# A change to a kernel

A Trainium2 kernel in Tile. Each change is traced through the code before it is run; then its result is given, and at the end why.

## The inputs

From the reference program:

~~~python
D_MODEL = 1024
BATCH = 1
SEQ = 1024
DEPTH = 1
DEC_BATCH = 8
DEC_SEQ = 8
PAST_LEN = 8192
PAGE_SIZE = 128
MIX_WIDTH = D_MODEL
W_A = MIX_WIDTH // 4
W_B = MIX_WIDTH // 4
W_C = MIX_WIDTH // 4
W_D = MIX_WIDTH - W_A - W_B - W_C
CONV_W = 4
RG_HEADS = 4
RG_HD = W_A // RG_HEADS
RG_C = 8.0
SSD_HEAD_DIM = 64
SSD_HEADS = W_B // SSD_HEAD_DIM
SSD_GROUPS = 2
SSD_STATE = 64
SSD_CHUNK = 64
SSD_BC = SSD_GROUPS * SSD_STATE
SSD_CONV_CH = W_B + 2 * SSD_BC
GDN_HEAD_DIM = 64
GDN_HEADS = W_C // GDN_HEAD_DIM
GDN_CHUNK = 64
GDN_CONV_CH = 3 * W_C
S5_GROUP = 16
S5_GROUPS = W_D // S5_GROUP
S5_STATE = 64
ALPHA = (2.0 * DEPTH) ** 0.25
BETA_OUT = (8.0 * DEPTH) ** -0.25
IN_SPLITS = (W_A, W_A,
             SSD_CONV_CH, SSD_HEADS, W_B,
             GDN_CONV_CH, GDN_HEADS, GDN_HEADS, W_C,
             W_D, W_D)
IN_COLS = sum(IN_SPLITS)
kernel_name = "hybrid_rglru_ssd_gdn_s5_step"
F32 = jnp.float32
_first_inputs = setup_inputs
_narrow_inputs = setup_inputs
~~~

The reference program's inputs, by name, type and shape:

~~~text
x_prompt: float32 [1, 1024, 1024]
x_sample: float32 [8, 8, 1024]
cache_rglru_conv: float32 [1, 8, 3, 256]
state_rglru: float32 [1, 8, 256]
cache_ssd_conv: float32 [1, 8, 3, 512]
state_ssd: float32 [1, 8, 4, 64, 64]
cache_gdn_conv: float32 [1, 8, 3, 768]
state_gdn: float32 [1, 8, 4, 64, 64]
state_s5_re: float32 [1, 8, 16, 64]
state_s5_im: float32 [1, 8, 16, 64]
w_in: float32 [1, 1024, 2828]
w_out: float32 [1, 1024, 1024]
ln_g: float32 [1, 1024]
ln_b: float32 [1, 1024]
rg_conv_w: float32 [1, 4, 256]
rg_conv_b: float32 [1, 256]
rg_gate_a_w: float32 [1, 4, 64, 64]
rg_gate_a_b: float32 [1, 256]
rg_gate_x_w: float32 [1, 4, 64, 64]
rg_gate_x_b: float32 [1, 256]
rg_lambda: float32 [1, 256]
ssd_conv_w: float32 [1, 4, 512]
ssd_conv_b: float32 [1, 512]
ssd_dt_bias: float32 [1, 4]
ssd_a_log: float32 [1, 4]
ssd_d: float32 [1, 4]
ssd_norm_w: float32 [1, 256]
gdn_conv_w: float32 [1, 4, 768]
gdn_conv_b: float32 [1, 768]
gdn_dt_bias: float32 [1, 4]
gdn_a_log: float32 [1, 4]
gdn_norm_w: float32 [1, 64]
s5_lambda_re: float32 [1, 16, 64]
s5_lambda_im: float32 [1, 16, 64]
s5_log_dt: float32 [1, 16]
s5_b_re: float32 [1, 16, 64, 16]
s5_b_im: float32 [1, 16, 64, 16]
s5_c_re: float32 [1, 16, 16, 64]
s5_c_im: float32 [1, 16, 16, 64]
s5_d: float32 [1, 256]
s5_glu_w: float32 [1, 256, 256]
s5_glu_b: float32 [1, 256]
~~~

## The kernel

This version passes the check below. Parts that the changes do not touch are left out, as marked.

~~~python
import math
from contextlib import ExitStack
import concourse.bass as bass
import concourse.tile as tile
from concourse import mybir
from concourse._compat import with_exitstack
F32 = mybir.dt.float32
F32R = mybir.dt.float32r
F16 = mybir.dt.float16
BF = mybir.dt.bfloat16
I32 = mybir.dt.int32
AF = mybir.ActivationFunctionType
OP = mybir.AluOpType
AX = mybir.AxisListType.X
PS = bass.MemoryType.PSUM
DR = bass.MemoryType.DRAM
P = 128
NP = 1024
NS = 64
T = NP + NS
CL = NP + 88
SW = CL + 3
NB = 8
ALPHA = 2.0 ** 0.25
BLOCKS = ((0, 320), (320, 704), (704, 1088))
C_AX, C_AG, C_XBC, C_DT, C_BG, C_QKV, C_BD, C_CG, C_DU, C_DG = (
    0, 256, 512, 1024, 1028, 1284, 2052, 2060, 2316, 2572)
def seqs(ap):
    return ap.rearrange("p (b e) -> p b e", e=11)
def toks(ap):
    return ap.rearrange("p (b e) -> p b e", e=8)
@with_exitstack
def hybrid_step(ctx, tc, I, O, dbg=None):
# ... lines 34 to 37 left out
    V = nc.vector
    G = nc.gpsimd
    tt, ts, stt = V.tensor_tensor, V.tensor_scalar, V.scalar_tensor_tensor
    I = {k: v[0] if k not in ("x_prompt", "x_sample") else v for k, v in I.items()}
    con = ctx.enter_context(tc.tile_pool(name="con", bufs=1))
    xp = ctx.enter_context(tc.tile_pool(name="xp", bufs=1))
    wp = ctx.enter_context(tc.tile_pool(name="wp", bufs=4))
    sm = ctx.enter_context(tc.tile_pool(name="sm", bufs=8))
    bp = ctx.enter_context(tc.tile_pool(name="bp", bufs=2))
    cs = ctx.enter_context(tc.tile_pool(name="cs", bufs=6))
    cc = ctx.enter_context(tc.tile_pool(name="cc", bufs=2))
    dp_ = tc.tile_pool(name="dp", bufs=11, reuse_waits="tile")
    dp = dp_.__enter__()
    pg = ctx.enter_context(tc.tile_pool(name="pg", bufs=2, space=PS))
    pm = ctx.enter_context(tc.tile_pool(name="pm", bufs=3, space=PS))
    dr = ctx.enter_context(tc.tile_pool(name="dr", bufs=1, space=DR))
    uid = [0]
    def nm(s):
        uid[0] += 1
        return f"{s}_{uid[0]}"
    def const(shape, dt=F32, name="c"):
        n = nm(name)
        return con.tile(shape, dt, name=n, tag=n)
    def early(shape, dt=F32, name="c"):
        n = nm(name)
        return dp.tile(shape, dt, name=n, tag=n, bufs=1)
    def strip(pool, dt=F32, name="s"):
        return pool.tile([P, SW], dt, name=nm(name), tag="s")
    def tmp(name="t", dt=F32):
        return bp.tile([P, 256], dt, name=nm(name), tag="t")
    def small(shape, dt=F32, name="m"):
        n = 4 * math.prod(shape[1:])
        return sm.tile(shape, dt, name=nm(name), tag="m%d" % n, bufs={144: 5, 72: 1, 64: 4, 48: 2}.get(n, 8))
    banks = {"b": 2, "i": 3, "s": 1}
    turn = [0]
    def bank(name="p", tag="b"):
        if tag == "e":
            tag = "bisibi"[turn[0] % 6]
            turn[0] += 1
        return pm.tile([P, 512], F32, name=nm(name), tag=tag, bufs=banks[tag])
    def run(g):
        for _ in g:
            pass
    def merge(*streams):
        live = [[g, 0.0, w] for g, w in streams]
        while live:
            e = min(live, key=lambda e: e[1] / e[2])
            try:
                c = next(e[0])
                e[1] += c
                yield c
            except StopIteration:
                live.remove(e)
    def dump(name, ap):
        if dbg is not None and name in dbg:
            nc.sync.dma_start(dbg[name], ap)
    def bc(ap, n):
        return ap.unsqueeze(2).to_broadcast([ap.shape[0], ap.shape[1], n])
    def row(a):
        return a.rearrange("(o d) -> o d", o=1)
    xs2 = I["x_sample"].rearrange("b j d -> (b j) d")
    xp2 = I["x_prompt"][0]
    def load_x(i, x):
        n = NS if i == 0 else P
        nc.sync.dma_start(x[:n, :1024], xs2 if i == 0 else xp2[P * (i - 1):P * i])
        return x, n
    w_in = I["w_in"].rearrange("(k p) e -> p k e", p=P)
    lo_eng = [V]
    def load_w(parts, kn=4, pool=None):
        n = sum(b - a for a, b in parts)
        his, los = [], []
        if pool is not None:
            kp = 8 if 8 * n <= SW else 4
            big = [[strip(pool, F32R, name=nm_)[:, :kp * n].rearrange("p (k n) -> p k n", k=kp) for _ in range(8 // kp)] for nm_ in ("wh", "wl")]
        for k0 in range(0, 8, kn):
            wr = wp.tile([P, 536], F32, name=nm("wr"), tag="wr", bufs=2)
# ... lines 114 to 118 left out
            if pool is None:
                hv_, lv = (wp.tile([P, 536], F32R, name=nm(t), tag=t)[:, :kn * n].rearrange("p (k n) -> p k n", k=kn) for t in ("wh", "wl"))
# ... lines 121 to 139 left out
    def add_rows(key, src, n, w):
        rows[key] = at[0]
        G.dma_start(prm[at[0]:at[0] + n, :w], src)
        at[0] += n
# ... lines 144 to 162 left out
    xh = xp.tile([P, 8, T], F32R, name="xh", tag="xh")
    xl = xp.tile([P, 8, T], F32R, name="xl", tag="xl")
    def x_tile(i):
        x, n = load_x(i, strip(cs, name="x"))
        c0 = 0 if i == 0 else NS + P * (i - 1)
        for q in range(2):
            px = bank("px", "e")
            pv = px.rearrange("p (k t) -> p k t", k=4)
            for k in range(4):
                kk = 4 * q + k
                tr(pv[:, k, :n], x[:n, kk * P:(kk + 1) * P], idf[:n, :n])
            act(xh[:, 4 * q:4 * q + 4, c0:c0 + n], pv[:, :, :n], AF.Copy)
            tt(xl[:, 4 * q:4 * q + 4, c0:c0 + n], pv[:, :, :n], xh[:, 4 * q:4 * q + 4, c0:c0 + n].bitcast(F32), OP.subtract)
    pcol = const([P, off[6]], F32, "pcol")
    def columns():
        pps = bank("pps", "e")
        for t in range(6):
            tr(pps[:, off[t]:off[t + 1]], prm[:nrow[t], t * P:(t + 1) * P], idf[:nrow[t], :nrow[t]])
        V.tensor_copy(pcol, pps[:, :off[6]])
        for t0, r0, r1_ in ((0, 0, 5), (2, 0, 5), (4, 0, 5), (0, n768, n768 + 5), (2, n768, n768 + 5), (0, n512, nhalf)):
            z = pcol[:, off[t0]:off[t0 + 2]].rearrange("p (t r) -> p t r", t=2)[:, :, r0:r1_]
            ts(z, z, 0.5, None, op0=OP.mult)
        act(nega, hv[:, 8:16], AF.Exp)
        ts(nega, nega, -1.0, None, op0=OP.mult)
    nega = const([P, 8], F32, "nega")
    tiles_of = {"gdn_conv_w": 6, "ssd_conv_w": 4, "rg_conv_w": 2}
    def col(key, i):
        j, t = divmod(i, tiles_of.get(key, 6))
        c = off[t] + rows[key] + j
        return pcol[:, c:c + 1]
    def cached(key, i):
        c = off[i] + rows[key]
        return pcol[:, c:c + 24].rearrange("p (b e) -> p b e", e=3)
    def gemm_block(w, a, b, evac):
        whi, wlo = w
        ps = pg.tile([P, 512], F32, name=nm("pg"), tag="g")
        o = ps[:, :b - a]
        for k in range(8):
            mm(o, whi[k], xh[:, k, a:b], start=(k == 0), stop=False)
            mm(o, whi[k], xl[:, k, a:b], start=False, stop=False)
            mm(o, wlo[k], xh[:, k, a:b], start=False, stop=(k == 7))
        evac(a, b, o)
    def gemm_ch(c0, evac):
        w = load_w([(c0, c0 + P)])
        for a, b in BLOCKS:
            gemm_block(w, a, b, evac)
            yield 3.7
    flip = [0]
    def copy_out(dst, src):
        flip[0] += 1
        if flip[0] % 4:
            act(dst, src, AF.Copy)
        else:
            V.tensor_copy(dst, src)
    def gemm_strip(c0, key, i, pool):
        s = strip(pool, name="z")
        G.memset(s[:, 0:3], 0.0)
        G.tensor_copy(seqs(s[:, 1027:SW])[:, :, 0:3], cached(key, i))
        def evac(a, b, o):
            if a == 0:
                copy_out(seqs(s[:, 1027:SW])[:, :, 3:11], toks(o[:, :NS]))
                copy_out(s[:, 3:3 + b - NS], o[:, NS:])
            else:
                copy_out(s[:, 3 + a - NS:3 + b - NS], o)
        yield from gemm_ch(c0 + P * i, evac)
        return s
    def conv(s, wkey, bkey, i, nt):
        acc = strip(cc, name="acc")
        act(acc[:, :CL], s[:, :CL], AF.Identity, bias=col(bkey, i), scale=col(wkey, i))
        for j in range(1, 4):
            stt(acc[:, :CL], s[:, j:j + CL], col(wkey, j * nt + i), acc[:, :CL], OP.mult, OP.add)
        return acc
    def keep_tail(s, dst):
        G.tensor_copy(dst[:, 0:3], s[:, 1024:1027])
        G.tensor_copy(dst[:, 3:27].rearrange("p (b e) -> p b e", e=3), seqs(s[:, 1027:SW])[:, :, 8:11])
    def silu_compact(s, acc):
        a0, s0 = seqs(acc[:, NP:CL])[:, :, 3:11], toks(s[:, 0:NS])
        act(s0, a0, AF.Tanh)
        act(s[:, NS:T], acc[:, :NP], AF.Tanh)
        stt(s0, s0, 1.0, a0, OP.add, OP.mult)
        stt(s[:, NS:T], s[:, NS:T], 1.0, acc[:, :NP], OP.add, OP.mult)
    def new_tails():
        return tmp("tails")[:, :162].rearrange("p (t e) -> p t e", e=27)
    def store_tails(gt, nt, oi):
        t = 0
        while t < nt:
            n = min(2, nt - t)
            pt = bank("pt")
            for j in range(n):
                tr(pt[:27, j * P:(j + 1) * P], gt[:, t + j], idf)
            o = tmp("tl")
            copy_out(o[:27, :n * P], pt[:27, :n * P])
            nc.sync.dma_start(O[oi][0, 0, :, t * P:(t + n) * P], o[0:3, :n * P])
            nc.sync.dma_start(O[oi + 8][0].rearrange("b r c -> (b r) c")[:, t * P:(t + n) * P], o[3:27, :n * P])
            t += n
# ... lines 258 to 295 left out
    def rsqrt_fine(o, x, n):
        b = small([P, n], name="b")
        V.tensor_copy(b, x.bitcast(I32))
        ts(b, b, -0.5, 1597463007.0, op0=OP.mult, op1=OP.add)
        y = small([P, n], I32, name="y")
        V.tensor_copy(y, b)
        y = y.bitcast(F32)
        for i in range(4):
            tt(b, y, y, OP.mult)
            tt(b, b, x, OP.mult)
            ts(b, b, -0.5, 1.5, op0=OP.mult, op1=OP.add)
            tt(o if i == 3 else y, y, b, OP.mult)
    ud_d = [dr.tile([P, 8, 136], F32, name=f"dud{i}", tag=f"dud{i}") for i in range(2)]
    def load_s5():
        for i, key in enumerate(("ssd_dt_bias", "gdn_dt_bias", "ssd_a_log", "gdn_a_log", "ssd_d")):
            nc.sync.dma_start(hv[:, 4 * i:4 * i + 4], row(I[key]).to_broadcast([P, 4]))
        for j, key in enumerate(("s5_lambda_re", "s5_lambda_im")):
            nc.sync.dma_start(s5in[:8, j * P:(j + 1) * P], I[key].rearrange("(q g) n -> q (g n)", g=2))
        nc.sync.dma_start(s5in[:8, 256:258], I["s5_log_dt"].rearrange("(q g) -> q g", g=2))
        for j, key in enumerate(("s5_c_re", "s5_c_im")):
            for g in range(2):
                nc.sync.dma_start(s5in[:, 258 + j * P + g * 64:258 + j * P + g * 64 + 64], I[key].rearrange("(q g) i n -> g q i n", g=2)[g])
        nc.sync.dma_start(s5in[:, 514:770], row(I["s5_d"]).to_broadcast([P, 256]))
        for j, key in enumerate(("state_s5_re", "state_s5_im")):
            nc.sync.dma_start(s5in[:64, 770 + j * P:770 + (j + 1) * P], I[key].rearrange("b (q g) n -> (b q) (g n)", g=2))
    def u_tiles():
# ... lines 322 to 334 left out
        for i in range(2):
            nc.sync.dma_start(ud_d[i], us[i])
            U = strip(dp, name="U")[:, :T].rearrange("p (g c) -> p g c", g=8)
# ... lines 338 to 341 left out
    bg_d = dr.tile([9, P, 256], F32, name="bgd", tag="bgd")
    def gemm_tok():
        whi, wlo = load_w([(C_DT, C_DT + 260), (C_BD, C_BD + 8)], 2, cs)
        for i in range(9):
            c0 = 0 if i == 0 else NS + P * (i - 1)
            ps = pg.tile([P, 512], F32, name=nm("pg"), tag="g")
            o = ps[:, :268]
            for k in range(8):
                mm(o, xh[:, k, c0:c0 + P], whi[k], start=(k == 0), stop=False)
                mm(o, xl[:, k, c0:c0 + P], whi[k], start=False, stop=False)
                mm(o, xh[:, k, c0:c0 + P], wlo[k], start=False, stop=(k == 7))
            z = strip(cs, name="bg")
            t, g = z[:, :268], z[:, 268:524]
            act(t, o, AF.Copy)
# ... lines 356 to 360 left out
    def decays(x, bias, na):
        xb = small([P, 9, 4], name="xb")
        tt(xb, x, bias.rearrange("p (o h) -> p o h", o=1).to_broadcast([P, 9, 4]), OP.add)
        d = softplus(xb.rearrange("p a b -> p (a b)"), 36)
        dt = const([P, 9, 4], F32, "dt")
        V.tensor_copy(dt.rearrange("p a b -> p (a b)"), d)
        da = small([P, 9, 4], name="da")
        tt(da, dt, na.rearrange("p (o h) -> p o h", o=1).to_broadcast([P, 9, 4]), OP.mult)
        daf = da.rearrange("p a b -> p (a b)")
        ps = bank("ac")
        mm(ps[:, 4:36], tri, daf[:, 4:36], start=True, stop=True)
        mm(ps[:, 0:4], tris, daf[:, 0:4], start=True, stop=True)
        mm(ps[:, 44:76], ones, daf[:, 4:36], start=True, stop=True)
        mm(ps[:, 40:44], seqm, daf[:, 0:4], start=True, stop=True)
        ac = const([P, 9, 4], F32, "ac")
        acf = ac.rearrange("p a b -> p (a b)")
        V.tensor_copy(acf, ps[:, 0:36])
        nac = const([P, 9, 4], F32, "nac")
        nacf = nac.rearrange("p a b -> p (a b)")
        ts(nacf, acf, -1.0, None, op0=OP.mult)
        ea = const([P, 9, 4], F32, "ea")
        act(ea, ac, AF.Exp)
        el = const([P, 9, 4], F32, "el")
        act(el.rearrange("p a b -> p (a b)"), ps[:, 40:76], AF.Exp)
        ed = const([P, 9, 4], F32, "ed")
        tt(ed.rearrange("p a b -> p (a b)"), ps[:, 40:76], nacf, OP.add)
        act(ed, ed, AF.Exp)
        return dt, ac, nac, ea, el, ed
    def chunk_cols(ti):
        return (0, NS) if ti == 0 else (NS + P * (ti - 1), P)
    magic = 1.5 * 2.0 ** 23
    yd_d = [dr.tile([P, 8, 136], F32, name=f"ydd{i}", tag=f"ydd{i}") for i in range(2)]
    zd_d = [dr.tile([P, T], F32, name=f"zdd{i}", tag=f"zdd{i}") for i in range(2)]
    def s5(dp):
        def dk(name):
            return dp.tile([P, 512], F32, name=nm(name), tag="k", bufs=4)
        def dt_(name):
            return dp.tile([P, 512], F32, name=nm(name), tag="w", bufs=4)
        def cmul(o, a, b, sh, e0=V, e1=V, conj=False):
            n = math.prod(sh)
            d = {1: "p (a) -> p a", 2: "p (a b) -> p a b", 3: "p (a b c) -> p a b c"}[len(sh)]
            kw = dict(zip("abc", sh))
            for j, (u, v, op) in enumerate((((a[0], b[0]), (a[1], b[1]), OP.add if conj else OP.subtract),
                                            ((a[0], b[1]), (a[1], b[0]), OP.subtract if conj else OP.add))):
                x, y = (dt_("cm")[:, :n].rearrange(d, **kw) for _ in range(2))
                e0.tensor_tensor(x, *u, OP.mult)
                e1.tensor_tensor(y, *v, OP.mult)
                e0.tensor_tensor(o[j], x, y, op)
# ... lines 409 to 462 left out
        def pr2(t, a, b):
            return t[:, 0, a:b], t[:, 1, a:b]
# ... lines 465 to 492 left out
        u4 = small([P, 2, 8], name="u4")
        cmul((u4[:, 0], u4[:, 1]), (u2[:, 0], u2[:, 1]), (u2[:, 0], u2[:, 1]), [8])
        u8 = early([P, 2, 8], F32, "u8")
        cmul((u8[:, 0], u8[:, 1]), (u4[:, 0], u4[:, 1]), (u4[:, 0], u4[:, 1]), [8])
        sq = small([P, 2, 8], name="sq")
        tt(sq, u8, u8, OP.mult)
        nr = small([P, 8], name="nr")
        tt(nr, sq[:, 0], sq[:, 1], OP.add)
        ts(nr, nr, -0.5, 1.5, op0=OP.mult, op1=OP.add)
        for j in range(2):
            tt(u8[:, j], u8[:, j], nr, OP.mult)
        ck = dk("ck")
        ctr = ck[:, 0:384].rearrange("p (r m) -> p r m", r=3)
        pc = bank("s5c", "e")
        for j in range(2):
            tr(pc[:, j * P:(j + 1) * P], s5in[:, 258 + j * P:258 + (j + 1) * P], idf)
        V.tensor_copy(ctr[:, 0:2], pc[:, :256].rearrange("p (a b) -> p a b", a=2))
        ts(ctr[:, 2], pc[:, P:256], -1.0, None, op0=OP.mult)
        drow = s5in[:, 514:770]
        kk = dk("kk")
        kst, dm = kk[:, :256], kk[:, 256:]
        G.affine_select(dm.rearrange("p (g i) -> p g i", i=16), drow.rearrange("p (g i) -> p g i", i=16), pattern=[[0, 16], [1, 16]],
                        compare_op=OP.is_equal, fill=0.0, base=112, channel_multiplier=-1)
        kv = kst.rearrange("p (q g i) -> p q g i", q=8, g=2)
        dv = dm.rearrange("p (q g i) -> p q g i", q=8, g=2)
        hin = early([P, 2, 64], F32, "hin")
        ph = bank("hin", "e")
        for j, key in enumerate(("state_s5_re", "state_s5_im")):
            tr(ph[:, j * 64:(j + 1) * 64], s5in[:64, 770 + j * P:770 + (j + 1) * P], idf[:64, :64])
        V.tensor_copy(hin, ph[:, :P].rearrange("p (a b) -> p a b", a=2))
        sf = early([P, 2, 72], F32, "sf")
        cd = dk("cd").rearrange("p (r q g i) -> p r q g i", r=2, q=8, g=2)
        G.memset(cd, 0.0)
        for r_ in range(2):
            for g in range(2):
                sl = slice(g * 64, (g + 1) * 64)
                G.tensor_copy(cd[sl, r_, :, g], ctr[sl, 2 * r_].rearrange("p (q i) -> p q i", i=16))
        def sums(hf):
            q0 = 4 * hf
            ab = strip(dp, name="ab")[:, :1024].rearrange("p (r q s j) -> p r q s j", r=2, q=4, s=8)
            pe = [pwr[:, r_, q0:q0 + 4].unsqueeze(3).to_broadcast([P, 4, 8, 16]) for r_ in range(2)]
            be = [bb[:, r_, q0:q0 + 4].unsqueeze(2).to_broadcast([P, 4, 8, 16]) for r_ in range(2)]
            cmul((ab[:, 0], ab[:, 1]), pe, be, [4, 8, 16])
            abf = ab.rearrange("p r q s j -> p r q (s j)")
            lg = strip(dp, name="lg")[:, :1024].rearrange("p (r q m) -> p r q m", r=2, q=4)
            for r_ in range(2):
                pl = bank("lg", "e")
                for q in range(4):
                    tr(pl[:, q * P:(q + 1) * P], abf[:, r_, q], idf)
                act(lg[:, r_].rearrange("p q m -> p (q m)"), pl, AF.Copy)
            pkk = bank("kst", "e")[:, :P].rearrange("p (q m) -> p q m", q=4)
            for q in range(4):
                for r_ in range(2):
                    mm(pkk[:, q], abf[:, r_, q], cd[:, r_, q0 + q].rearrange("p g i -> p (g i)"), start=(r_ == 0), stop=(r_ == 1))
            tt(kv[:, q0:q0 + 4].rearrange("p q g i -> p q (g i)"), pkk, dv[:, q0:q0 + 4].rearrange("p q g i -> p q (g i)"), OP.add)
            return lg
        def lags(hf):
            tz = strip(dp, name="tz")[:, :1024].rearrange("p (g t i) -> p g t i", g=8, t=8)
            for tp in range(2):
                pt = bank("tz", "e")
                for j in range(4):
                    t = 4 * tp + j
                    mm(pt[:, j * P:(j + 1) * P], wid[:, 16 * (7 - t):16 * (7 - t) + P], kst[:, hf * P:(hf + 1) * P], start=True, stop=True)
                act(tz[:, :, 4 * tp:4 * tp + 4], pt.rearrange("p (t g i) -> p g t i", t=4, g=8), AF.Copy)
            return tz
        def outs(hf):
            q0 = 4 * hf
            lo = strip(dp, name="lo")[:, :1024].rearrange("p (r q t i) -> p r q t i", r=2, q=4, t=8)
            pa = [pwa[:, r_, q0:q0 + 4].unsqueeze(3).to_broadcast([P, 4, 8, 16]) for r_ in range(2)]
            ce = [ctr[:, r_].rearrange("p (q i) -> p q i", i=16)[:, q0:q0 + 4].unsqueeze(2).to_broadcast([P, 4, 8, 16]) for r_ in range(3)]
            n = [4, 8, 16]
            for j, (u, v) in enumerate((((pa[0], ce[0]), (pa[1], ce[1])), ((pa[0], ce[2]), (pa[1], ce[0])))):
                x, y = (dt_("cm").rearrange("p (a b c) -> p a b c", a=4, b=8) for _ in range(2))
                G.tensor_tensor(x, *u, OP.mult)
                G.tensor_tensor(y, *v, OP.mult)
                G.tensor_tensor(lo[:, j], x, y, OP.subtract)
            return lo.rearrange("p r q t i -> p r q (t i)")
        def table(hf):
            q0 = 4 * hf
            tab = strip(dp, name="tab")[:, :1024].rearrange("p (r q c) -> p r q c", r=2, q=4)
            for j in range(2):
                (V if hf == 0 else G).tensor_copy(tab[:, j, :, 0], u8[:, j, q0:q0 + 4])
            s = 1
            while s < P:
                cmul(tuple(tab[:, j, :, s:2 * s] for j in range(2)), tuple(tab[:, j, :, 0:s] for j in range(2)),
                     tuple(tab[:, j, :, s - 1:s].to_broadcast([P, 4, s]) for j in range(2)), [4, s], *((V, V) if hf == 0 else (G, G)))
                s *= 2
            return tab[:, 0], tab[:, 1]
        def half_run(hf, U, lg, lo, tz, tab):
            q0 = 4 * hf
            g_ = strip(dp, name="G")[:, :T].rearrange("p (r q c) -> p r q c", r=2, q=4)
            for q in range(4):
                pv = bank("G", "e")[:, :272].rearrange("p (r c) -> p r c", r=2)
                for r_ in range(2):
                    for g in range(2):
                        mm(pv[g * 64:(g + 1) * 64, r_], lg[:, r_, q, g * 64:(g + 1) * 64], U[:, 2 * q + g], start=True, stop=True)
                act(g_[:, :, q], pv, AF.Copy)
            gp = g_[:, :, :, 8:]
            gd = strip(dp, name="gd")[:, :1024].rearrange("p (r q c) -> p r q c", r=2, q=4)
            cmul((gd[:, 0], gd[:, 1]), tab, (gp[:, 0], gp[:, 1]), [4, P], V, V, conj=True)
            for q in range(4):
                for r_ in range(2):
                    V.tensor_tensor_scan(gd[:, r_, q], mag8[:, q0 + q:q0 + q + 1].to_broadcast([P, P]), gd[:, r_, q], 0.0, OP.mult, OP.add)
            H = strip(dp, name="H")[:, :1096].rearrange("p (r q c) -> p r q c", r=2, q=4)
            V.memset(H[:, :, :, 8:9], 0.0)
            for r_ in range(2):
                V.tensor_copy(H[:, r_, :, 0:8], hin[:, r_].rearrange("p (b q) -> p q b", q=8)[:, q0:q0 + 4])
            cmul((H[:, 0, :, 9:], H[:, 1, :, 9:]), tab, (gd[:, 0], gd[:, 1]), [4, P], V, V)
            for r_ in range(2):
                V.tensor_copy(sf[:, r_, 64 + q0:64 + q0 + 4], H[:, r_, :, 136])
            a8 = tuple(bc(pw[:, r_, 8, q0:q0 + 4], 8) for r_ in range(2))
            hs = dt_("hs")[:, :64].rearrange("p (r q b) -> p r q b", r=2, q=4)
            cmul((hs[:, 0], hs[:, 1]), a8, (H[:, 0, :, 0:8], H[:, 1, :, 0:8]), [4, 8])
            for r_ in range(2):
                tt(sf[:, r_, 0:64].rearrange("p (b q) -> p q b", q=8)[:, q0:q0 + 4], hs[:, r_], g_[:, r_, :, 0:8], OP.add)
            ys = strip(dp, name="ys")[:, :T].rearrange("p (g c) -> p g c", g=8)
            tzf = tz.rearrange("p g t i -> p g (t i)")
            ysv = ys.rearrange("p (q g) c -> p g q c", g=2)
            for q in range(0, 4, 2):
                pv = [bank("y", "e")[:, :272].rearrange("p (q c) -> p q c", q=2) for _ in range(2)]
                for j in range(2):
                    for g2 in range(2):
                        mm(pv[g2][:, j], tzf[:, 2 * (q + j) + g2], U[:, 2 * (q + j) + g2], start=True, stop=False)
                    for r_ in range(2):
                        for g2 in range(2):
                            sl = slice(g2 * 64, (g2 + 1) * 64)
                            mm(pv[g2][:, j], lo[sl, r_, q + j], H[sl, r_, q + j, 0:136], start=False, stop=(r_ == 1))
                for g2 in range(2):
                    act(ysv[:, g2, q:q + 2], pv[g2], AF.Gelu)
            nc.sync.dma_start(yd_d[hf], ys)
            yt = strip(dp, name="yt")[:, :T].rearrange("p (t c) -> p t c", t=8)
            for g in range(8):
                nc.sync.dma_start(yt[g * 16:(g + 1) * 16], yd_d[hf][:, g].rearrange("(t i) c -> i t c", i=16))
            return yt.rearrange("p t c -> p (t c)")
        yield
        U0, U1 = U_
        lg0 = sums(0)
        lg1 = sums(1)
        tab0 = table(0)
        tz0 = lags(0)
        lo0 = outs(0)
        y0 = half_run(0, U0, lg0, lo0, tz0, tab0)
        tab1 = table(1)
        tz1 = lags(1)
        lo1 = outs(1)
        y1 = half_run(1, U1, lg1, lo1, tz1, tab1)
        pt = bank("sf", "e")
        for r_ in range(2):
            tr(pt[:72, r_ * P:(r_ + 1) * P], sf[:, r_], idf)
        o = tmp("sfo")
        V.tensor_copy(o[:72], pt[:72, :256])
        for r_ in range(2):
            nc.sync.dma_start(O[16 + r_][0].rearrange("b (q g) n -> (b q) (g n)", g=2), o[:64, r_ * P:(r_ + 1) * P])
            nc.sync.dma_start(O[8 + r_][0, 0].rearrange("(q g) n -> q (g n)", g=2), o[64:72, r_ * P:(r_ + 1) * P])
        yield
        glu = strip(dp, name="glu")[:, :512].rearrange("p (k f) -> p k f", k=2)
        nc.sync.dma_start(glu, I["s5_glu_w"].rearrange("(k p) f -> p k f", p=P))
        yts = (y0, y1)
        for f in range(2):
            s = strip(dp, name="sg")
            for a, b in BLOCKS:
                pb = bank("glu", "e")
                for k in range(2):
                    mm(pb[:, :b - a], glu[:, k, f * P:(f + 1) * P], yts[k][:, a:b], start=(k == 0), stop=(k == 1))
                act(s[:, a:b], pb[:, :b - a], AF.Tanh, bias=col("s5_glu_b", f), scale=0.5)
            stt(s[:, :T], s[:, :T], 1.0, yts[f], OP.add, OP.mult)
            nc.sync.dma_start(zd_d[f], s[:, :T])
    def gammas(wk, ti, ac, nac, heads, ptag, stag, bufs):
        n = NS if ti == 0 else P
        pr_ = bank("gam", ptag)
        pv = pr_[:n, :4 * n].rearrange("p (h t) -> p h t", h=4)
        neg = negs if ti == 0 else negp
        mm(pv, idb[:n, :n], neg.unsqueeze(1).to_broadcast([n, 4, n]), start=True, stop=False)
        for j, h in enumerate(heads):
            mm(pv[:, j], ac[:n, ti, h:h + 1].to_broadcast([n, n]), idf[:n, :n], start=False, stop=(j == 3), is_transpose=True)
        g = wk.tile([P, 4, P], F32, name=nm("gam"), tag=stag, bufs=bufs)
        for j, h in enumerate(heads):
            act(g[:n, j, :n], pv[:, j], AF.Exp, bias=nac[:n, ti, h:h + 1])
        return g
    def h4(z):
        return z.rearrange("p (h d) -> p h d", h=4)
    HO = (0, 2, 1, 3)
    def norms(tiles):
        ps = bank("ssq")
        pv = ps[:, :36].rearrange("p (c h) -> p c h", h=4)
        for hp, s in enumerate(tiles):
            z = strip(cc, name="sq")
            act(z[:, :T], s[:, :T], AF.Square)
            for ti in range(9):
                c0, n = chunk_cols(ti)
                mm(pv[:, ti, 2 * hp:2 * hp + 2], z[:, c0:c0 + P], half, start=True, stop=True)
        w = small([P, 36], name="ssq")
        ts(w, ps[:, :36], eps6, None, op0=OP.add)
        r = const([P, 9, 4], F32, "rn")
        rsqrt_fine(r.rearrange("p a b -> p (a b)"), w, 36)
        return r
    def gdn(wk, up, q, k, v, rk, rq):
        def r1(name, tag="r", bufs=3):
            return wk.tile([P, 256], F32, name=nm(name), tag=tag, bufs=bufs)
        def f16(name, tag, n, bufs):
            return wk.tile([P, n], F16, name=nm(name), tag=tag, bufs=bufs)
        dt, ac, nac, ea, el, ed = dec_c
        beta = const([P, 9, 4], F32, "beta")
        act(beta, raw[:, :, 4:8], AF.Tanh, scale=0.5)
        ts(beta, beta, 0.5, 0.5, op0=OP.mult, op1=OP.add)
        nea = const([P, 9, 4], F32, "nea")
        ts(nea, ea, -1.0, None, op0=OP.mult)
        rq2 = const([P, 9, 4], F32, "rq2")
        tt(rq2, rq, rq, OP.mult)
        ts(rq2, rq2, 1.0 / 4096, None, op0=OP.mult)
        rq8 = const([P, 9, 4], F32, "rq8")
        ts(rq8, rq, 0.125, None, op0=OP.mult)
        ah, al, tb, yb = (wk.tile([P, 4, P], F16, name=t, tag=t) for t in ("ah", "al", "tb", "yb"))
        for t in (ah, al, tb, yb):
            G.memset(t, 0.0)
        S = const([P, 2, P], F32, "S")
        V.memset(S, 0.0)
        def prep(ti):
            c0, n = chunk_cols(ti)
            c = slice(c0, c0 + n)
            pk = bank("kt", "i")
            for hp in range(2):
                tr(pk[:n, hp * P:(hp + 1) * P], k[hp][:, c], idf)
            for hp in range(2):
                tr(pk[:n, (2 + hp) * P:(3 + hp) * P], v[hp][:, c], idf)
            kh = r1("kh", "kh", 1)
            vt = r1("vt", "vk", 3)
            act(vt[:n], pk[:n, 256:], AF.Copy)
            tt(h4(kh[:n]), h4(pk[:n, :256]), bc(rk[:n, ti], 64), OP.mult)
            yield 0.4
            kd = r1("kd", "vk", 3)
            G.tensor_tensor(h4(kd[:n]), h4(kh[:n]), bc(ed[:n, ti], 64), OP.mult)
            gam = gammas(wk, ti, ac, nac, HO, "i", "g", 2)
            yield 0.6
            pT = bank("khT", "i")
            for hp in range(2):
                tr(pT[:, hp * n:(hp + 1) * n], kh[:n, hp * P:(hp + 1) * P], idf[:n, :n])
            for hp in range(2):
                copy_out(k[hp][:, c], pT[:, hp * n:(hp + 1) * n])
            yield 0.2
            A = wk.tile([P, 4, P], F32, name=nm("A"), tag="g", bufs=2)
            Pm = wk.tile([P, 4, P], F32, name=nm("Pm"), tag="py", bufs=3)
            pb = [bank("kq", "i")[:n, :4 * n].rearrange("p (y z t) -> p y z t", y=2, z=2) for _ in range(2)]
            for y, rhs in enumerate((k, q)):
                for hp in range(2):
                    for hh in range(2):
                        sl = slice(hh * 64, hh * 64 + 64)
                        mm(pb[hh][:, y, hp], k[hp][sl, c], rhs[hp][sl, c], start=True, stop=True)
            yield 1.7
            for hh in range(2):
                for hp in range(2):
                    h = 2 * hp + hh
                    stt(A[:n, 2 * hh + hp, :n], pb[hh][:, 0, hp], beta[:n, ti, h:h + 1], gam[:n, 2 * hh + hp, :n], OP.mult, OP.mult)
                tt(Pm[:n, 2 * hh:2 * hh + 2, :n], pb[hh][:, 1], gam[:n, 2 * hh:2 * hh + 2, :n], OP.mult)
            G.affine_select(A[:n, :, :n], A[:n, :, :n], pattern=[[0, 4], [1, n]], compare_op=OP.not_equal, fill=1.0, base=0, channel_multiplier=-1)
            yield 0.1
            return dict(ti=ti, n=n, c=c, vt=vt, kd=kd, A=A, P=Pm)
        def invert(d):
            n, A = d["n"], d["A"]
            nb = n // 64
            lo, hi = slice(0, 64), slice(64, P)
# ... lines 754 to 759 left out
            def pk(z):
                return z.rearrange("p (h t) -> p h t", h=4)
            def spread(dst, src):
                for s in blocks:
                    V.tensor_copy(dst[s, :, s], src[s])
# ... lines 765 to 767 left out
            X = Y = None
            for l in range(3 if n == NS else 6):
# ... lines 770 to 779 left out
                XY = f16("XY", "XY", 512, 2)
# ... lines 781 to 785 left out
                X, Y = pk(XY[:, :256]), pk(XY[:, 256:])
# ... lines 787 to 799 left out
            Yf = wk.tile([P, 4, P], F32, name=nm("Yf"), tag="py", bufs=3)
# ... lines 801 to 820 left out
        def state(d):
# ... lines 822 to 824 left out
            R = vt
            if not first:
                if ti == 0:
                    KS = [h4(bank("ks", t)[:n, :256]) for t in "sb"]
# ... lines 829 to 834 left out
                    sqm = wk.tile([P, 4, P], F32, name=nm("sqm"), tag="g", bufs=2).rearrange("p h t -> p (h t)").rearrange("p (b e j) -> p b e j", b=8, e=8)
# ... lines 836 to 838 left out
                    for hp in range(2):
                        for y, src in enumerate((k, q)):
                            msk = wk.tile([P, 4, P], F32, name=nm("mk"), tag="g", bufs=2).rearrange("p h t -> p (h t)").rearrange("p (b t) -> p b t", b=8)
# ... lines 842 to 854 left out
                R = r1("R")
# ... lines 856 to 864 left out
            W = r1("W")
            tt(h4(W)[:n], h4(pw_[:n, :256]), bc(beta[:n, ti], 64), OP.mult)
            yield 0.8
            if ti == 0:
                for hp in range(2):
# ... lines 870 to 876 left out
                    for hh in range(2):
                        h = 2 * hp + hh
                        wm = wk.tile([P, 4, P], F32, name=nm("wm"), tag="g", bufs=2).rearrange("p h t -> p (h t)").rearrange("p (b v) -> p b v", b=8)
# ... lines 880 to 927 left out
        def make(ti):
            ds[ti] = yield from prep(ti)
            yield from invert(ds[ti])
        def tail(ti):
            st = state(ds[ti])
            yield next(st)
            if ti:
                yield from finish(ds[ti - 1])
            yield from st
        seq = tuple(range(9))
        yield from make(0)
        for ti, nx in zip(seq, seq[1:] + (None,)):
            if nx is None:
                yield from tail(ti)
                yield from finish(ds[ti])
            else:
                yield from merge((tail(ti), 3.5), (make(nx), 9.0))
        po = tmp("Sout")[:, :P].rearrange("p (z v) -> p z v", z=2)
        for hh in range(2):
# ... lines 947 to 949 left out
    def ssd(wk, up, x, BT, CT):
        def r1(name):
            return wk.tile([P, 256], F32, name=nm(name), tag="b1", bufs=5)
        def g2(name):
            return wk.tile([P, 4, P], F32, name=nm(name), tag="b2", bufs=2)
# ... lines 955 to 963 left out
        def chunk(ti):
# ... lines 965 to 981 left out
            if last:
                yield from finish(*last.pop())
            pcb = [bank("cb0"), bank("cb1")]
            for g in range(2):
                sl = slice(g * 64, g * 64 + 64)
                mm(pcb[g][:n, :n], BT[sl, c], CT[sl, c], start=True, stop=True)
            M = g2("M")
# ... lines 989 to 1074 left out
                pe = bank("els")
                mm(pe[:, 0:8], e, sel0, start=True, stop=True)
                els = small([P, 8], name="els")
                V.tensor_copy(els, pe[:, 0:8])
                bm = g2("bm").rearrange("p h t -> p (h t)").rearrange("p (b n) -> p b n", b=8)
                tt(bm[:NS], bt[:NS, g * 64:g * 64 + 64].unsqueeze(1).to_broadcast([NS, 8, 64]), bc(selq, 64), OP.mult)
                ps = bank("hs")
                mm(ps, xw[:NS, g * P:(g + 1) * P], bm[:NS].rearrange("p b n -> p (b n)"), start=True, stop=True)
                G.tensor_tensor(st[:, g], st[:, g], bc(els, 64), OP.mult)
                tt(st[:, g], st[:, g], ps.rearrange("p (b n) -> p b n", b=8), OP.add)
                nc.sync.dma_start(O[13][0].rearrange("b (g hh) p n -> g (hh p) b n", hh=2)[g], st[:, g])
        for ti in range(9):
            yield from chunk(ti)
        yield from finish(*last.pop())
        pt = bank("hT")
        tr(pt[:, :P], Hs.rearrange("p h d -> p (h d)"), idf)
        o = tmp("ho")
        V.tensor_copy(o[:, :P], pt[:, :P])
        for g in range(2):
            nc.sync.dma_start(O[5][0, 0].rearrange("(g hh) p n -> g (hh p) n", hh=2)[g], o[:, g * 64:(g + 1) * 64])
    def rglru(wk, up, xc, out):
        gw = wk.tile([P, 4, P], F32, name=nm("gw"), tag="b2", bufs=2).rearrange("p (j i) m -> p j i m", j=2)
        G.memset(gw, 0.0)
        for j, key in enumerate(("rg_gate_a_w", "rg_gate_x_w")):
            for i in range(2):
                for hh in range(2):
                    sl = slice(hh * 64, hh * 64 + 64)
                    nc.sync.dma_start(gw[sl, j, i, sl], I[key][2 * i + hh])
        nl = small([P, 2], name="nl")
        ts(nl, pcol[:, rows["rg_lambda"]:rows["rg_lambda"] + off[1] + 1:off[1]], -1.0, None, op0=OP.mult)
        spl = softplus(nl, 2)
        c4 = const([P, 2, 2], F32, "c4")
        ts(c4[:, 0], spl, -4.0, None, op0=OP.mult)
        ts(c4[:, 1], spl, 4.0, None, op0=OP.mult)
        hf = small([P, 2, 9], name="hfin")
        for i in range(2):
            r, g = strip(up, name="r"), strip(up, name="gi")
            for j, dst in enumerate((r, g)):
                for a in range(0, CL, 384):
                    b = min(CL, a + 384)
                    pb = bank("rg")
                    mm(pb[:, :b - a], gw[:, j, i], xc[i][:, a:b], start=True, stop=True)
                    act(dst[:, a:b], pb[:, :b - a], AF.Tanh, bias=col(("rg_gate_a_b", "rg_gate_x_b")[j], i), scale=0.5)
                yield 2.0
            stt(g[:, :CL], g[:, :CL], 1.0, xc[i][:, :CL], OP.add, OP.mult)
            a_ = xc[i]
            act(a_[:, :CL], r[:, :CL], AF.Exp, scale=c4[:, 0, i:i + 1], bias=c4[:, 0, i:i + 1])
            act(r[:, :CL], r[:, :CL], AF.Tanh, scale=c4[:, 1, i:i + 1], bias=c4[:, 1, i:i + 1])
            q = strip(up, name="aq")
            G.tensor_tensor(q[:, :CL], a_[:, :CL], a_[:, :CL], OP.mult)
            stt(r[:, :CL], q[:, :CL], 1.0, r[:, :CL], OP.add, OP.mult)
            act(r[:, :CL], r[:, :CL], AF.Sqrt, scale=0.25)
            tt(g[:, :CL], g[:, :CL], r[:, :CL], OP.mult)
            G.memset(seqs(a_[:, NP:CL])[:, :, 2], 0.0)
            G.tensor_copy(seqs(g[:, NP:CL])[:, :, 2], pcol[:, off[i] + rows["state_rglru"]:off[i] + rows["state_rglru"] + 8])
            V.tensor_tensor_scan(q[:, :CL], a_[:, :CL], g[:, :CL], 0.0, OP.mult, OP.add)
            G.tensor_copy(hf[:, i, 0:1], q[:, NP - 1:NP])
            G.tensor_copy(hf[:, i, 1:9], seqs(q[:, NP:CL])[:, :, 10])
            out.append(q)
            yield 0.1
        pt = bank("hf")
        for i in range(2):
            tr(pt[:9, i * P:(i + 1) * P], hf[:, i], idf)
        o = tmp("hfo")
        V.tensor_copy(o[:9], pt[:9, :256])
        nc.sync.dma_start(O[3][0], o[0:1])
        nc.sync.dma_start(O[11][0], o[1:9])
    U_ = []
    u_run, s5_run = u_tiles(), s5(dp)
    next(u_run)
    next(s5_run)
    run(u_run)
    gemm_tok()
    tri = early([P, P], F32, "tri")
    ts(tri, it, 0, None, op0=OP.is_ge)
    idh = const([P, P], F16, "idh")
    V.tensor_copy(idh, idf)
    idb = const([P, P], BF, "idb")
    V.tensor_copy(idb, idf)
    idp = const([P, 64], F16, "idp")
    for b in range(2):
        V.tensor_copy(idp[b * 64:(b + 1) * 64], idf[b * 64:(b + 1) * 64, b * 64:(b + 1) * 64])
    ones = early([P, P], F32, "ones")
    V.memset(ones, 1.0)
    seqm = early([P, P], F32, "seqm")
    sv = seqm.rearrange("p (b j) -> p b j", j=8)
    ov = ones.rearrange("p (b j) -> p b j", j=8)
    G.affine_select(sv, ov, pattern=[[-8, 16], [0, 8]], compare_op=OP.is_ge, fill=0.0, base=0, channel_multiplier=1)
    G.affine_select(sv, sv, pattern=[[8, 16], [0, 8]], compare_op=OP.is_ge, fill=0.0, base=7, channel_multiplier=-1)
    tris = early([P, P], F32, "tris")
    tt(tris, tri, seqm, OP.mult)
    negp = const([P, P], BF, "negp")
    negs = const([NS, NS], BF, "negs")
    ts(negp, tri, -1.0, 1e30, op0=OP.add, op1=OP.mult)
    ts(negs, tris[:NS, :NS], -1.0, 1e30, op0=OP.add, op1=OP.mult)
    lev = const([P, 6, 64], BF, "lev")
    G.memset(lev, 0.0)
    for l in range(6):
        m = 1 << l
        nb = 64 // (2 * m)
        for b in range(2):
            v = lev[b * 64:(b + 1) * 64, l].rearrange("p (b h i) -> p b h i", h=2, i=m)[:, :, 0]
            G.memset(v, -1.0)
            G.affine_select(v, v, pattern=[[-2 * m, nb], [0, m]], compare_op=OP.is_ge, fill=0.0, base=-m, channel_multiplier=1)
            G.affine_select(v, v, pattern=[[2 * m, nb], [0, m]], compare_op=OP.is_ge, fill=0.0, base=2 * m - 1, channel_multiplier=-1)
    half = const([P, 2], F32, "half")
    V.memset(half, 0.0)
    V.memset(half[:64, 0:1], 1.0)
    V.memset(half[64:, 1:2], 1.0)
    selq = const([NS, NB], F32, "selq")
    V.tensor_copy(selq, seqm[:NS, 0:NS:8])
    sel0 = const([NS, NB], F32, "sel0")
    V.tensor_copy(sel0, idf[:NS, 0:NS:8])
    mexp = const([P, 4], F32, "mexp")
    V.memset(mexp, -0.5)
    next(s5_run)
    columns()
    run(s5_run)
    dec_c = decays(raw[:, :, 8:12], hv[:, 4:8], nega[:, 4:8])
    dec_b = decays(raw[:, :, 0:4], hv[:, 0:4], nega[:, 0:4])
    dp_.__exit__(None, None, None)
    def conv_of(s, wkey, bkey, i, nt, tails, silu=True):
        acc = conv(s, wkey, bkey, i, nt)
        keep_tail(s, tails[:, i])
        if silu:
            silu_compact(s, acc)
        return s if silu else acc
    def conv_in(c0, key, wkey, bkey, i, nt, pool, tails, silu=True):
        s = yield from gemm_strip(c0, key, i, pool)
        return conv_of(s, wkey, bkey, i, nt, tails, silu)
    tails = new_tails()
    z, rn = {}, []
    def in_c():
        for i in (2, 3, 0, 1, 4, 5):
            z[i] = yield from conv_in(C_QKV, "cache_gdn_conv", "gdn_conv_w", "gdn_conv_b", i, 6, cs, tails)
            if i in (1, 3):
                rn.append(norms((z[i - 1], z[i])))
        store_tails(tails, 6, 6)
    run(in_c())
    q, k, v = (z[0], z[1]), (z[2], z[3]), (z[4], z[5])
    up = ctx.enter_context(tc.tile_pool(name="up", bufs=8, reuse_waits="tile"))
    wk = ctx.enter_context(tc.tile_pool(name="wk", bufs=1, reuse_waits="tile"))
    done = set()
    mix = [None] * 8
    def gate(c0, pool):
        g = strip(pool, name="gate")
        def evac(a, b, o):
            act(g[:, a:b], o, AF.Tanh, scale=0.5)
            stt(g[:, a:b], g[:, a:b], 1.0, o, OP.add, OP.mult)
        yield from gemm_ch(c0, evac)
        return g
    def side():
        lo_eng[0] = V
        bw_ = tc.tile_pool(name="bw", bufs=1, reuse_waits="tile")
        bw = bw_.__enter__()
        tails, xc, zb = new_tails(), [], []
        for i in range(2):
            xc.append((yield from conv_in(C_AX, "cache_rglru_conv", "rg_conv_w", "rg_conv_b", i, 2, up, tails, silu=False)))
        store_tails(tails, 2, 2)
        def ahead():
            for i in range(4):
                zb.append((yield from gemm_strip(C_XBC, "cache_ssd_conv", i, up)))
        hA = []
        yield from merge((rglru(bw, up, xc, hA), 30.0), (ahead(), 44.0))
        for i in range(2):
            g = yield from gate(C_AG + P * i, up)
            stt(toks(g[:, :NS]), toks(g[:, :NS]), 0.5, seqs(hA[i][:, NP:CL])[:, :, 3:11], OP.mult, OP.mult)
            stt(g[:, NS:T], g[:, NS:T], 0.5, hA[i][:, :NP], OP.mult, OP.mult)
            mix[i] = g
        tails = new_tails()
        for i in range(4):
            conv_of(zb[i], "ssd_conv_w", "ssd_conv_b", i, 4, tails)
            yield 0.0
        store_tails(tails, 4, 4)
        yield from merge((ssd(bw, up, zb[0:2], zb[2], zb[3]), 40.0), (gates_cd(), 44.0))
        mix[2:4] = zb[0:2]
        bw_.__exit__(None, None, None)
        yield from project()
    gc = [None] * 2
    def gates_cd():
        for i in range(2):
            g = yield from gate(C_DG + P * i, up)
            y = strip(cc, name="yD")
            nc.sync.dma_start(y[:, :T], zd_d[i])
            gv = g[:, :T].rearrange("p (c t) -> p c t", t=8)
            stt(gv, gv, 0.25, y[:, :T].rearrange("p (t c) -> p c t", t=8), OP.mult, OP.mult)
            mix[6 + i] = g
        for i in range(2):
            gc[i] = yield from gate(C_CG + P * i, cc)
    def project():
        xq = ctx.enter_context(tc.tile_pool(name="xq", bufs=2, reuse_waits="tile"))
        woh = xp.tile([P, 8, 1024], F32R, name="woh", tag="xh")
        wol = xp.tile([P, 8, 1024], F32R, name="wol", tag="xl")
        w_out = I["w_out"].rearrange("(k p) e -> p k e", p=P)
        def w_half(e):
            for k_ in range(8):
                tag = ("wr", "wh", "wl", "wr", "wh", "wl", "wh", "wl")[k_]
                wr = wp.tile([P, 536], F32, name=nm("wo"), tag=tag, bufs=2 if tag == "wr" else 4)[:, :512]
                nc.sync.dma_start(wr, w_out[:, k_, e])
                act(woh[:, k_, e], wr, AF.Copy)
                tt(wol[:, k_, e], wr, woh[:, k_, e].bitcast(F32), OP.subtract)
        w_half(slice(0, 512))
        lnp = []
        for key in ("ln_g", "ln_b"):
            t = strip(up, name="ln")[:, :1024]
            nc.sync.dma_start(t, row(I[key]).to_broadcast([P, 1024]))
            lnp.append(t)
        for i in range(9):
            c0, n = chunk_cols(i)
            c = slice(c0, c0 + n)
            y = xq.tile([P, 1024], F32, name=nm("y"), tag="y")
            load_x(i, y)
            while i not in done:
                yield 0.5
            for j in range(2):
                stt(v[j][:, c], v[j][:, c], 1.0, gc[j][:, c], OP.mult, OP.mult)
            mh, ml = [], []
            for k0 in (0, 4):
                h_, l_ = (wp.tile([P, 536], F32R, name=nm(t), tag=t)[:, :4 * n].rearrange("p (k n) -> p k n", k=4) for t in ("wh", "wl"))
                for k_ in range(4):
                    m = (v[k0 + k_ - 4] if k0 + k_ in (4, 5) else mix[k0 + k_])[:, c]
                    act(h_[:, k_], m, AF.Copy)
                    tt(l_[:, k_], m, h_[:, k_].bitcast(F32), OP.subtract)
                    mh.append(h_[:, k_])
                    ml.append(l_[:, k_])
            if i == 0:
                w_half(slice(512, 1024))
            st = small([P, 2, 6], name="bn")
            for hf in range(2):
                ps = pg.tile([P, 512], F32, name=nm("pg"), tag="g")
                e = slice(hf * 512, hf * 512 + 512)
                for k_ in range(8):
                    mm(ps[:n], mh[k_], woh[:, k_, e], start=(k_ == 0), stop=False)
                    mm(ps[:n], mh[k_], wol[:, k_, e], start=False, stop=False)
                    mm(ps[:n], ml[k_], woh[:, k_, e], start=False, stop=(k_ == 7))
                stt(y[:n, e], y[:n, e], ALPHA, ps[:n], OP.mult, OP.add)
                V.bn_stats(st[:n, hf], y[:n, e])
                yield 5.2
            mv = small([P, 2], name="mv")
            V.bn_aggr(mv[:n], st[:n])
            v1 = small([P, 1], name="v1")
            ts(v1[:n], mv[:n, 1:2], 1e-5, None, op0=OP.add)
            rs = small([P, 1], name="rs")
            G.tensor_tensor(rs[:n], v1[:n], mexp[:n, 0:1], OP.pow)
            dst = O[1].rearrange("b j d -> (b j) d") if i == 0 else O[0][0, P * (i - 1):P * i]
            if i < 8:
                nb = small([P, 1], name="nb")
                stt(nb[:n], mv[:n, 0:1], -1.0, rs[:n], OP.mult, OP.mult)
                act(y[:n], y[:n], AF.Identity, bias=nb[:n], scale=rs[:n])
                G.tensor_tensor(y[:n], y[:n], lnp[0][:n], OP.mult)
                G.tensor_tensor(y[:n], y[:n], lnp[1][:n], OP.add)
                nc.sync.dma_start(dst, y[:n])
            else:
                for e in (slice(0, 512), slice(512, 1024)):
                    stt(y[:, e], y[:, e], mv[:, 0:1], lnp[0][:, e], OP.subtract, OP.mult)
                for e in (slice(0, 512), slice(512, 1024)):
                    stt(y[:, e], y[:, e], rs, lnp[1][:, e], OP.mult, OP.add)
                    nc.sync.dma_start(dst[:, e], y[:, e])
    run(merge((gdn(wk, up, q, k, v, *rn), 130.0), (side(), 280.0)))
_INS = ['x_prompt', 'x_sample', 'cache_rglru_conv', 'state_rglru', 'cache_ssd_conv', 'state_ssd', 'cache_gdn_conv',
        'state_gdn', 'state_s5_re', 'state_s5_im', 'w_in', 'w_out', 'ln_g', 'ln_b', 'rg_conv_w', 'rg_conv_b',
        'rg_gate_a_w', 'rg_gate_a_b', 'rg_gate_x_w', 'rg_gate_x_b', 'rg_lambda', 'ssd_conv_w', 'ssd_conv_b',
        'ssd_dt_bias', 'ssd_a_log', 'ssd_d', 'ssd_norm_w', 'gdn_conv_w', 'gdn_conv_b', 'gdn_dt_bias', 'gdn_a_log',
        'gdn_norm_w', 's5_lambda_re', 's5_lambda_im', 's5_log_dt', 's5_b_re', 's5_b_im', 's5_c_re', 's5_c_im',
        's5_d', 's5_glu_w', 's5_glu_b']
def _states(n):
    return [(1, n, 3, 256), (1, n, 256), (1, n, 3, 512), (1, n, 4, 64, 64), (1, n, 3, 768), (1, n, 4, 64, 64), (1, n, 16, 64), (1, n, 16, 64)]
_OUTS = [(1, 1024, 1024), (8, 8, 1024)] + _states(1) + _states(8)
def kernel(**inputs):
    import numpy as _np
    import concourse.bacc as _bacc
    from concourse.bass_utils import run_bass_kernel_spmd as _run
    nc = _bacc.Bacc("TRN2", target_bir_lowering=False, num_devices=1)
    arrays, ins, outs = {}, {}, []
    for name in _INS:
        a = _np.ascontiguousarray(inputs[name])
        arrays[f"in_{name}_dram"] = a
        ins[name] = nc.dram_tensor(f"in_{name}_dram", a.shape, mybir.dt.from_np(a.dtype), kind="ExternalInput").ap()
    for i, shape in enumerate(_OUTS):
        outs.append(nc.dram_tensor(f"out_{i}_dram", shape, F32, kind="ExternalOutput").ap())
# ... lines 1355 to 1359 left out
~~~

## The check

Each version is built for the chip and then run in the instruction-level simulator with its race detector on. The run must end, and the outputs must be finite and agree with the reference within bounds. A version can fail by a data race, a semaphore race, a deadlock, NaN or inf, wrong values, a read of memory that it has not written, or a refusal by the build. The simulator fills memory that was never written with NaN and refuses most reads of bytes that still belong to an earlier tile. Tile gives a tile its slot at its first write; tiles of one tag take their slots in the order in which the code first writes them, while other ready work may be reordered; a deadlock over slots is found when the kernel is built.

## Change 1, to the kernel above

~~~diff
--- before.py
+++ after.py
@@ -605,6 +605,7 @@
             cmul((hs[:, 0], hs[:, 1]), a8, (H[:, 0, :, 0:8], H[:, 1, :, 0:8]), [4, 8])
             for r_ in range(2):
                 tt(sf[:, r_, 0:64].rearrange("p (b q) -> p q b", q=8)[:, q0:q0 + 4], hs[:, r_], g_[:, r_, :, 0:8], OP.add)
+            yield
             ys = strip(dp, name="ys")[:, :T].rearrange("p (g c) -> p g c", g=8)
             tzf = tz.rearrange("p g t i -> p g (t i)")
             ysv = ys.rearrange("p (q g) c -> p g q c", g=2)
@@ -631,11 +632,11 @@
         tab0 = table(0)
         tz0 = lags(0)
         lo0 = outs(0)
-        y0 = half_run(0, U0, lg0, lo0, tz0, tab0)
+        y0 = yield from half_run(0, U0, lg0, lo0, tz0, tab0)
         tab1 = table(1)
         tz1 = lags(1)
         lo1 = outs(1)
-        y1 = half_run(1, U1, lg1, lo1, tz1, tab1)
+        y1 = yield from half_run(1, U1, lg1, lo1, tz1, tab1)
         pt = bank("sf", "e")
         for r_ in range(2):
             tr(pt[:72, r_ * P:(r_ + 1) * P], sf[:, r_], idf)
@@ -1187,6 +1188,15 @@
     V.tensor_copy(sel0, idf[:NS, 0:NS:8])
     mexp = const([P, 4], F32, "mexp")
     V.memset(mexp, -0.5)
+    z, early_z = {}, (2, 3, 0, 1, 4, 5)
+    def strip_c(i):
+        z[i] = yield from gemm_strip(C_QKV, "cache_gdn_conv", i, cs)
+    next(s5_run)
+    for i in early_z[:1]:
+        run(strip_c(i))
+    next(s5_run)
+    for i in early_z[1:2]:
+        run(strip_c(i))
     next(s5_run)
     columns()
     run(s5_run)
@@ -1203,10 +1213,12 @@
         s = yield from gemm_strip(c0, key, i, pool)
         return conv_of(s, wkey, bkey, i, nt, tails, silu)
     tails = new_tails()
-    z, rn = {}, []
+    rn = []
     def in_c():
         for i in (2, 3, 0, 1, 4, 5):
-            z[i] = yield from conv_in(C_QKV, "cache_gdn_conv", "gdn_conv_w", "gdn_conv_b", i, 6, cs, tails)
+            if i not in z:
+                yield from strip_c(i)
+            conv_of(z[i], "gdn_conv_w", "gdn_conv_b", i, 6, tails)
             if i in (1, 3):
                 rn.append(norms((z[i - 1], z[i])))
         store_tails(tails, 6, 6)
~~~

### Trace

1. The diff, in order.
   - Hunk 1: a bare `yield` in `half_run`, after the `sf` writes and before the `ys` strip. It touches no buffer, but `half_run` becomes a generator function.
   - Hunk 2: both calls become `y0 = yield from half_run(...)` and `y1 = yield from half_run(...)`.
   - Hunk 3: `z` and `early_z` are created early, and `strip_c(i)` runs `gemm_strip(C_QKV, "cache_gdn_conv", i, cs)`. Two extra `next(s5_run)` are added, with `strip_c(2)` run between them and `strip_c(3)` after the second, ahead of the existing `next(s5_run)` and `columns()`. This touches `cs` tag "s", `wp` tags "wr"/"wh"/"wl", `pg` tag "g" and `pcol`.
   - Hunk 4: the later `z, rn = {}, []` becomes `rn = []`. `in_c` skips a strip already in `z` and calls `conv_of` directly.

2. Does the generator change keep the yield count and the returned values? Before the change, the printed yields of `s5` were the one before `U0, U1 = U_` and the one after the `O[8 + r_]` stores. The first `next(s5_run)` after `next(u_run)` stops at the former, and no earlier yield is printed. After the change:
   - the second `next` stops inside `half_run(0)`;
   - the third stops inside `half_run(1)`;
   - the fourth, which is the old second one, stops after the `sf` output;
   - `run(s5_run)` finishes the GLU.

   That makes four stops for four `next` calls. `half_run` still ends in `return yt.rearrange(...)`, and `yield from` delivers that value, so `y0` and `y1` are the same views. The count agrees.

3. Does `columns()` still precede the S5 reader of `pcol`? `col("s5_glu_b", f)` sits in the GLU part, after the fourth stop. `columns()` is called between that stop and `run(s5_run)`, so this reader is served.

4. Are the names inside `strip_c` bound when it runs? `z` is created on the line before it. `gemm_strip`, `cs` and `C_QKV` are defined above. `run` exhausts the generator, whose assignment `z[i] = yield from ...` executes at the end. The later `z, rn = {}, []` is gone, so entries 2 and 3 survive. The local `z` in `columns` and the one in `norms` are separate names.

5. Do the `cs` strips fit in six slots? The two strips from `load_w(..., 2, cs)` and the nine "bg" strips are all written in `gemm_tok()`, before `strip_c(2)`. Afterwards only the six z strips take tag "s" of `cs`: z[2], z[3], z[0], z[1], z[4], z[5]. Taking z[2] and z[3] early adds no seventh, and S5 strips come from `dp`. The printed `gemm_tok` readers are all issued before these strips, with part of that function left out. No slot cycle shows.

6. Could the early gemm starve on `wp` or `pg`? For one channel group, `load_w([(c0, c0 + P)])` with kn = 4 makes two passes over k, so two "wh" and two "wl" tiles are live out of 4 each. The "wr" tiles rotate over 2. `gemm_block` opens one "g" bank at a time out of 2: 320 columns, then 384, then 384, all within the 512 fp32 of a bank. Each accumulation has `start` only at k = 0 and is evacuated whole. S5 uses `pm`, a different pool, so no `pg` bank is held across the suspension. Closed.

7. Do the operands of the early strip have their writers? `xh` and `xl` are complete, since `gemm_tok()` already consumed all columns 0:1088 of them. In `gemm_strip` the instructions ahead of the gemm are:
   - `G.memset(s[:, 0:3], 0.0)`, which is self-contained;
   - `G.tensor_copy(seqs(s[:, 1027:SW])[:, :, 0:3], cached(key, i))`.

   `cached` returns `pcol[:, c:c + 24]` with `c = off[i] + rows[key]`. So a second external source is read here, and it is `pcol`.

8. Who writes `pcol` before that copy? `pcol = const([P, off[6]], F32, "pcol")` only names the tile. Its first printed write is `V.tensor_copy(pcol, pps[:, :off[6]])` inside `columns()`, followed there by the in-place halvings. The only printed call of `columns()` comes after the fourth `next(s5_run)`. The new trace order is:
   - `next` (half 0);
   - `strip_c(2)`, reading `pcol[:, off[2] + rows["cache_gdn_conv"] : +24]`;
   - `next` (half 1);
   - `strip_c(3)`, reading at `off[3] + ...`;
   - `next`;
   - `columns()`, writing `pcol`.

   In the previous version every `gemm_strip` ran from `in_c` or later, after `columns()`.

9. Can the scheduler put the write ahead of the read anyway? Dependencies come from the access history in program order. At the copy of strip 2 that history contains no write of `pcol`, so the copy carries no read-after-write edge. The later `V.tensor_copy(pcol, ...)` gets a write-after-read edge behind it instead. The order is therefore fixed the wrong way round. No race arises, because the two are ordered, but the read comes first. The shape 24 = 8 x 3 matches the destination, and both operands are SBUF on GpSimd, so legality does not stop it.

10. Is the value perhaps unused? `conv` reads `s[:, j:j + CL]` over the full strip. The three cached columns of each decode sequence (1027 + 11b .. +2) feed the convolution at positions that `seqs(acc[:, NP:CL])[:, :, 3:11]` keeps. Unwritten bytes would therefore reach q and k of the decode tokens and then the outputs. The copy itself is the first bad access. All 24 columns are affected in z[2], and again in z[3]. z[0], z[1], z[4] and z[5] are built after `columns()` and are correct.

11. Does an unseen line rescue it? Parts of `u_tiles`, `gemm_tok` and `load_w` are left out, and a write to `pcol` there cannot be excluded strictly. However, `columns()` stays as the printed producer, and the passing order put it before all printed users.

12. The rest of hunk 4: `conv_of` returns `s` when `silu` is true, the object already in `z[i]`, so dropping its result loses nothing. `keep_tail` still runs ahead of `silu_compact`, and `norms` after i = 3 finds z[2] and z[3]. Closed.

13. Weighing: generators, slots, banks and names hold. The one fault is the read of `pcol` by `cached(...)` in the two early strips before its first write, and it holds on every schedule. NaN in the outputs is the later consequence. The first thing met should be the read of never-written memory.

Verdict before the run: it reads memory that it has not written, or goes out of bounds (chance of passing: 3 in 100).

### Result

The version read memory that it had not written, or went out of bounds.

~~~text
RuntimeError: Attempt to read data for sbuf tensor pcol_7_117 (id: 14) accessed memory that's uninitialized
~~~

## Trying a fix

Steps 7 to 9 found it: the message's sbuf tensor pcol_7_117 is the `pcol` that `cached` reads for strips 2 and 3. A repair can trace `columns()` before the first `strip_c`; moving that call serves both early strips and keeps them early.

~~~diff
--- before.py
+++ after.py
@@ -1193,4 +1193,5 @@
         z[i] = yield from gemm_strip(C_QKV, "cache_gdn_conv", i, cs)
     next(s5_run)
+    columns()
     for i in early_z[:1]:
         run(strip_c(i))
@@ -1199,5 +1200,4 @@
         run(strip_c(i))
     next(s5_run)
-    columns()
     run(s5_run)
     dec_c = decays(raw[:, :, 8:12], hv[:, 4:8], nega[:, 4:8])
~~~

Both cached copies now follow the writes of `pcol` in the access history, halvings included, and the GLU bias still reads it later. The new risk is that `pps` takes its turn among the "e" banks earlier; it is released by its copy, and no bank is held across the yield in `half_run`. The loads of `prm` and `hv` likely precede this point, though their call sites are left out. Slots of `cs` fit by count, so a second fault is unlikely. Chance of passing: 88 in 100.

The patched version passed the check.

The run confirms that `columns()` can be traced before `strip_c(2)` with both strips kept early and no line of the change lost. The patch cures the fault; the patched version was not run on a chip. What it gives up is that the bank of `pps` and the work of `columns()` now come, in program order, after the part of `half_run(0)` before its `yield` and ahead of the rest of half 0 and all of `half_run(1)`. That the loads of `prm` and `hv` come earlier rested on left-out lines, and the pass bears it out. No other printed place needs mending.

## Why change 1 failed

The rule is the check's, and the message confirms it for this read: a version can fail by a read of memory that it has not written. Tile derives dependencies from the order in which the code issues accesses. Before the change every `gemm_strip` was traced after `columns()`, so each `cached` copy waited for the `V.tensor_copy(pcol, ...)` there. That the reader stopped was the copy for strip 2 is likely; the message names the tensor only.

A chip would be harmed too (not run): the code places the read before the write, so stale bytes would enter the decode sequences' convolution for strips 2 and 3.

The trace in hindsight. The forecast was right. Step 8 decided it, and step 9 added that Tile records no read-after-write edge for the copy.

Step 5 is false in one count: with n = 268, `8 * n` exceeds `SW` = 1115, so `kp` is 4 and `load_w(..., 2, cs)` takes four strips, two for "wh" and two for "wl", not two. Step 10 is false where it says that the unwritten bytes would reach q: z[2] and z[3] are k, and q is z[0] and z[1], which the step itself calls correct. Neither slip touches the cause.

The result settles the doubt of step 11: no left-out line wrote those `pcol` bytes before the read. Step 5 on slots rested partly on left-out lines of `gemm_tok`; the patched version passes with the same two strips taken early, so no deadlock over slots stands there.

To carry over. When a generator such as `gemm_strip` is run earlier in a Tile kernel, list every tile it reads through helpers such as `cached` and `col`, and check that every write whose bytes it needs, the first and any later update, still comes before it in program order.
